# A change to a kernel

A Trainium2 kernel in raw Bass. Each change is traced through the code before it is run; then its result is given, and at the end why.

## The inputs

From the reference program:

~~~python
D_MODEL = 1024
BATCH = 1
SEQ = 256
DEPTH = 2
CHUNK = 64
Q_BLOCK = 128
SSD_HEADS = 16
SSD_HEAD_DIM = 64
SSD_INNER = SSD_HEADS * SSD_HEAD_DIM
SSD_GROUPS = 2
SSD_STATE = 128
SSD_CONV = 4
SSD_CONV_DIM = SSD_INNER + 2 * SSD_GROUPS * SSD_STATE
SB_HEADS = 8
SB_HEAD_DIM = 64
SB_WIDTH = SB_HEADS * SB_HEAD_DIM
MLA_HEADS = 8
MLA_Q_RANK = 256
MLA_KV_RANK = 128
MLA_NOPE = 64
MLA_ROPE = 32
MLA_V = 64
ROPE_THETA = 10000.0
FOX_HEADS = 8
FOX_HEAD_DIM = 64
FOX_WIDTH = FOX_HEADS * FOX_HEAD_DIM
EVEN_IN = SSD_INNER + SSD_CONV_DIM + SSD_HEADS + 3 * SB_WIDTH
EVEN_OUT = SSD_INNER + SB_WIDTH
ODD_IN = MLA_Q_RANK + MLA_KV_RANK + MLA_ROPE + 3 * FOX_WIDTH + FOX_HEADS
ODD_OUT = MLA_HEADS * MLA_V + FOX_WIDTH
MOE_GROUPS = 4
MOE_EXPERTS_PER_GROUP = 4
MOE_EXPERTS = MOE_GROUPS * MOE_EXPERTS_PER_GROUP
MOE_TOP_K = 2
MOE_FF = 256
DEEPNORM_ALPHA = (2.0 * DEPTH) ** 0.25
DEEPNORM_BETA = (8.0 * DEPTH) ** -0.25
LN_EPS = 1e-5
RMS_EPS = 1e-6
N_EVEN = (DEPTH + 1) // 2
def setup_inputs(seed=0):
    out = dict(first_inputs(seed))
    for name, value in second_inputs(seed + 1).items():
        if name != "x":
            out[name + "_2"] = value
    return out
def setup_inputs(seed=0):
    import zlib
    import numpy as np
    out = dict(_drawn_inputs(seed))
    spreads = {}
    factors = {'ev_d_skip': 6.202,
     'ev_norm_g': 2.96,
     'od_q_norm_g': 8.0,
     'od_kv_norm_g': 8.0,
     'moe_b_group': 8.0,
     'moe_b_expert': 4.306,
     'l1_da_q_norm_2': 3.183,
     'l1_da_k_norm_2': 3.714,
     'l1_da_lambda_q1_2': 2.964,
     'l1_da_lambda_q2_2': 3.185,
     'l1_da_subln_2': 3.279,
     'l1_moe_norm_2': 3.969}
    for name, (base, spread) in spreads.items():
        noise = np.random.default_rng([zlib.crc32(name.encode()), seed]).standard_normal(out[name].shape)
        drawn = base * np.exp(spread * noise) if base else spread * noise
        out[name] = __import__('jax').numpy.asarray(drawn.astype(out[name].dtype))
    for name, factor in factors.items():
        out[name] = (out[name] * factor).astype(out[name].dtype)
    return out
~~~

## The kernel

This version passes the check below. Parts that the changes do not touch are left out, as marked.

~~~python
import math
import numpy as np
import concourse.bass as bass
from concourse import mybir
F32 = mybir.dt.float32
F32R = mybir.dt.float32r
I32 = mybir.dt.int32
ALU = mybir.AluOpType
ACT = mybir.ActivationFunctionType
AX = mybir.AxisListType.X
P = 128
D = 1024
S = 256
T = S // P
DC = D // P
SSD_H, SSD_P, SSD_G, SSD_N = 16, 64, 2, 128
SSD_INNER = SSD_H * SSD_P
CONV_K = 4
# ... lines 19 to 21 left out
HD = 64
SB_W = SB_H * HD
Q_RANK, KV_RANK, NOPE, ROPE, V_DIM = 256, 128, 64, 32, 64
MLA_H = 8
MLA_K = NOPE + ROPE
OD_CF = Q_RANK + KV_RANK + ROPE + 8
FOX_H = 8
# ... lines 29 to 32 left out
DA_H = 8
ROT = 16
BLK = 256
# ... lines 36 to 38 left out
ALPHA = 4.0 ** 0.25
LN_EPS, RMS_EPS = 1e-5, 1e-6
LAMBDA_INIT = 0.8 - 0.6 * math.exp(-0.3)
NEG = -1.0e30
PW = 4096
PSLOTS = 2
# ... lines 45 to 50 left out
def piece_plan():
# ... lines 52 to 55 left out
    def columns(source, a, b):
        return add(source, "columns", a, b, (DC, b - a))
# ... lines 58 to 64 left out
    even += [("xbc", "feat", columns("ev_w_in", o + 512 * i, o + 512 * (i + 1)), 512) for i in (2, 0, 1)]
    even += [("z", "tok", columns("ev_w_in", 0, 512), 512), ("z", "tok", columns("ev_w_in", 512, 1024), 512)]
# ... lines 67 to 69 left out
    odd = [("cf", "tok", add("od_w_in", "two", o, o + 1536, (DC, OD_CF)), OD_CF),
           ("q", "feat", columns("od_w_in", o, o + 512), 512), ("k", "feat", columns("od_w_in", o + 512, o + 1024), 512)]
    up = add("od_w_q_up", "up", 0, Q_RANK, (2 * MLA_H * MLA_K + MLA_H * (NOPE + V_DIM),))
    odd.append(("v", "tok", columns("od_w_in", o + 1024, o + 1536), 512))
    odd_out = [rows("od_w_out", k) for k in range(2)]
    ends.append(len(table))
    sg = [("z", "tok", columns("l0_sg_w_in_2", 512 * i, 512 * (i + 1)), 512) for i in range(8)]
# ... lines 77 to 83 stand in the diff
            (up, spatial), ends)
def piece_array(inputs):
    flat = []
    for source, cut, a, b, _ in piece_plan()[0]:
        m = inputs[source]
        m = m[0] if source[:3] in ("ev_", "od_") else m
        if cut == "columns":
# ... lines 91 to 93 left out
        elif cut == "two":
            m = np.concatenate([m[:, :a], m[:, b:]], axis=1)
# ... lines 96 to 110 left out
def parameter_array(inputs):
# ... lines 112 to 116 left out
    parts = {
# ... lines 118 to 125 left out
        "subln": np.tile(np.tile(inputs["l1_da_subln_2"], 4).reshape(P, 4), (1, 2)), "tables": shape_tables().reshape(T, P, 40).transpose(1, 0, 2),
# ... lines 127 to 132 left out
        parts[name] = inputs[name]
    return np.concatenate([np.ascontiguousarray(parts[name]).reshape(P, -1) for name, _ in PARAMETERS], axis=1)
def build(nc, w, out):
    sems = {}
    def sem(name):
        if name not in sems:
            sems[name] = nc.alloc_semaphore(name)
        return sems[name]
# ... lines 141 to 152 left out
    ident = sb("ident", [P, P])
# ... lines 154 to 156 left out
    mask_causal = sb("mask_causal", [P, 3, P])
# ... lines 158 to 164 left out
    psum = [nc.alloc_psum_tensor(f"bank{i}", [P, 512], F32).ap() for i in range(8)]
    par, par_at = {}, 0
# ... lines 167 to 170 left out
        par[name] = ap if len(shape) == 1 else ap.rearrange("p (a b) -> p a b", a=shape[0])
# ... lines 172 to 178 left out
    even_pieces, odd_pieces, sg_pieces, da_pieces = (plans[t] for t in ("ev", "od", "sg", "da"))
    even_out, odd_out, sg_out, da_out = (outs[t] for t in ("ev", "od", "sg", "da"))
    piece_at = [0]
    for _, _, _, _, shape in piece_list:
# ... lines 183 to 187 left out
    def piece_ap(n):
        shape = piece_list[n][4]
        return piece_flat(n) if len(shape) == 1 else piece_flat(n).rearrange("p (a b) -> p a b", a=shape[0])
    FIRST_P, FIRST_O, PHASE, MIXER = {}, {}, {}, {}
# ... lines 192 to 198 left out
    FIRST_U = {"odd": 0, "dat": MLA_H + FOX_H}
    OD_BANK = (0, 2, 4, 6)
# ... lines 201 to 205 left out
    TILES = [slice(j * P, (j + 1) * P) for j in range(T)]
    def tile_wait(eng, t, j):
        eng.wait_ge(sem("h_ready"), T * (PHASE[t] - 1) + j + 1)
    def full_wait(eng, t, half, n):
        eng.wait_ge(sem(f"bank{half}_full"), FIRST_P[t] + n + 1)
    def read_wait(eng, t, half, n):
        eng.wait_ge(sem(f"bank{half}_read"), FIRST_P[t] + n)
# ... lines 213 to 215 left out
        for k, (_, _, n, _) in enumerate(plan):
            released[n] = ("pj_split", 4 * (FIRST_P[t] + k + 1))
        for k, n in enumerate(outs):
            released[n] = ("out_piece", FIRST_O[t] - MIXER[t] + k + 1) if k + 1 < len(outs) else ("out_tile", T * (MIXER[t] + 1))
    released[odd_up] = ("od_up", 4)
    released[sg_spatial] = ("sg_w_turned", 1)
    def piece_wait(eng, n):
        eng.wait_ge(sem(f"piece_landed{n % PSLOTS}"), 32 * (n // PSLOTS + n % PSLOTS))
    counts = {"dve": 0, "act": 0}
    def vlink(ins, *also):
        counts["dve"] += 1
        ins.then_inc(sem("vector_step"), 1)
        nc.vector.wait_ge(sem("vector_step"), counts["dve"])
        for s in also:
            nc.vector.sem_inc(s, 1)
    V = nc.vector
    arena_used = []
    def minus_abs(dst, x):
        return V.scalar_tensor_tensor(out=dst, in0=x, scalar=-1.0, in1=x, op0=ALU.mult, op1=ALU.min)
# ... lines 235 to 254 left out
        at = small_at[0]
# ... lines 256 to 263 left out
    def over(ap, axis, n):
        a = ap.unsqueeze(axis)
        shape = list(a.shape)
        shape[axis] = n
        return a.to_broadcast(shape)
    stats, moments = tiny(T, 2, 6), tiny(T, 2)
    sq, rstd, minus_half = tiny(T), tiny(T), tiny(1)
# ... lines 271 to 275 left out
    def root_ask_vector():
        roots["asked"] += 1
        V.sem_inc(sem("root_asked"), 1)
    def root_wait_vector():
        V.wait_ge(sem("root_found"), roots["asked"])
    def rsqrt_vector():
        root_ask_vector()
        root_wait_vector()
# ... lines 284 to 286 left out
        vlink(V.bn_aggr(out=moments[:, j, :], in_=stats[:, j]))
# ... lines 288 to 291 left out
        vlink(V.scalar_tensor_tensor(out=h[:, j, :], in0=h[:, j, :], scalar=moments[:, j, 0:1], in1=norm_vec[:, 0:D],
                                     op0=ALU.subtract, op1=ALU.mult))
    def layer_norm_end(j):
        root_wait_vector()
        vlink(V.scalar_tensor_tensor(out=h[:, j, :], in0=h[:, j, :], scalar=rstd[:, j:j + 1], in1=norm_vec[:, D:2 * D],
                                     op0=ALU.mult, op1=ALU.add), sem("h_ready"))
    def rms_begin(j):
        tile_moments(j)
        vlink(V.scalar_tensor_tensor(out=sq[:, j:j + 1], in0=moments[:, j, 0:1], scalar=moments[:, j, 0:1],
                                     in1=moments[:, j, 1:2], op0=ALU.mult, op1=ALU.add))
# ... lines 302 to 305 left out
        V.sem_inc(sem("rms_ready"), 1)
# ... lines 307 to 350 left out
        nc.tensor.matmul(bank, a_lo, b_hi, start=start, stop=False)
        nc.tensor.matmul(bank, a_hi, b_lo, start=False, stop=False)
        return nc.tensor.matmul(bank, a_hi, b_hi, start=False, stop=stop)
    pj_hi, pj_lo = parts_at("pj_hi", ffw_gu_at, DC, 512), parts_at("pj_lo", ffw_gu_at + 4 * DC * 512, DC, 512)
    xm_hi, xm_lo = parts_at("xm_hi", ffw_d_at, DC, S), parts_at("xm_lo", ffw_d_at + 4 * DC * S, DC, S)
    PLANS = {"ev": even_pieces, "od": odd_pieces, "sg": sg_pieces, "da": da_pieces}
    def x_lo_vector(t, b):
        V.wait_ge(sem("x_hi_ready"), DC // 2 * MIXER[t] + b + 1)
        cs = slice(2 * b, 2 * b + 2)
        V.tensor_tensor(xm_lo[:, cs, :], xT[:, cs, :], xm_hi[:, cs, :].bitcast(F32), ALU.subtract)\
            .then_inc(sem("x_split"), 1)
    def piece_hi_scalar(act, t, n, ks=range(4)):
        if n == len(PLANS[t]):
            return
        _, _, g, cols = PLANS[t][n]
        piece_wait(act, g)
        for k in ks:
            if n and k < 3:
                act.wait_ge(sem("pj_used"), 3 * (FIRST_P[t] + n - 1) + k + 1)
            elif n:
                full_wait(act, t, 1, n - 1)
            nc.scalar.copy(pj_hi[:, 2 * k:2 * k + 2, 0:cols], piece_ap(g)[:, 2 * k:2 * k + 2, :]).then_inc(sem("pj_hi_ready"), 1)
    def piece_lo_vector(dve, t, n, ks):
        if n == len(PLANS[t]):
            return
        _, _, g, cols = PLANS[t][n]
        for k in ks:
            dve.wait_ge(sem("pj_hi_ready"), 4 * (FIRST_P[t] + n) + k + 1)
            cs = slice(2 * k, 2 * k + 2)
            V.tensor_tensor(pj_lo[:, cs, 0:cols], piece_ap(g)[:, cs, :], pj_hi[:, cs, 0:cols].bitcast(F32),
                            ALU.subtract).then_inc(sem("pj_split"), 1)
    def project_first_tensor(pe, t, first_bank):
        _, _, _, cols = PLANS[t][0]
        for j in range(T):
            turn_tile_tensor(pe, t, j)
            for k in range(4):
                if k % 2 == 0:
                    pe.wait_ge(sem("x_split"), 4 * MIXER[t] + 2 * j + k // 2 + 1)
                if j == 0:
                    pe.wait_ge(sem("pj_split"), 4 * FIRST_P[t] + k + 1)
                for c in (2 * k, 2 * k + 1):
                    last = three_products(psum[first_bank + j][:, 0:cols], (xm_hi[:, c, TILES[j]], xm_lo[:, c, TILES[j]]),
                                          (pj_hi[:, c, 0:cols], pj_lo[:, c, 0:cols]), c == 0, c == DC - 1)
                if k == 3:
                    last.then_inc(sem(f"bank{j}_full"), 1)
                elif j:
                    last.then_inc(sem("pj_used"), 1)
# ... lines 398 to 406 left out
    def project_piece(pe, t, n, first_bank):
        for k in range(4):
            project_quarter(pe, t, n, k, first_bank)
    def project_quarter(pe, t, n, k, first_bank):
        _, kind, g, cols = PLANS[t][n]
        if n == 0:
            pe.wait_ge(sem("x_split"), DC // 2 * MIXER[t] + k + 1)
        pe.wait_ge(sem("pj_split"), 4 * (FIRST_P[t] + n) + k + 1)
        for c in (2 * k, 2 * k + 1):
            for half in range(2):
                bank = psum[first_bank + half]
                if kind == "tok":
                    rows_ = slice(half * P, (half + 1) * P)
                    last = three_products(bank[:, 0:cols], (xm_hi[:, c, rows_], xm_lo[:, c, rows_]),
                                          (pj_hi[:, c, 0:cols], pj_lo[:, c, 0:cols]), c == 0, c == DC - 1)
                else:
                    for m in range(2):
                        ws = slice((2 * half + m) * P, (2 * half + m + 1) * P)
                        last = three_products(bank[:, m * S:(m + 1) * S], (pj_hi[:, c, ws], pj_lo[:, c, ws]),
                                              (xm_hi[:, c, :], xm_lo[:, c, :]), c == 0 and m == 0, c == DC - 1 and m == 1)
                if c == DC - 1:
                    last.then_inc(sem(f"bank{half}_full"), 1)
        if k < 3:
            last.then_inc(sem("pj_used"), 1)
    def out_tensor(pe, t, mix, mixT, plan):
        pe.wait_ge(sem("mix_ready"), MIXER[t] + 1)
# ... lines 433 to 438 left out
                        pe.wait_ge(sem("mixt_read"), 2 * FIRST_O[t] + g // 4 - 1)
# ... lines 440 to 444 left out
                        last.then_inc(sem("mixt_turned"), 1)
        for k, n in enumerate(plan):
            piece_wait(pe, n)
            pe.wait_ge(sem("mixt_read"), 2 * FIRST_O[t] + 2 * k + 2)
# ... lines 449 to 456 left out
                    last.then_inc(sem("out_tile"), 1)
            if k < len(plan) - 1:
                last.then_inc(sem("out_piece"), 1)
    def out_add_vector(t, j, scale, *done):
        V.wait_ge(sem("out_tile"), T * MIXER[t] + j + 1)
        for half in range(2):
# ... lines 463 to 465 left out
    def mixed_features_vector(t, mixT, n_pieces, gain=None):
        for g in range(2 * n_pieces):
            V.wait_ge(sem("mixt_turned"), 2 * FIRST_O[t] + g + 1)
            k, c0 = g // 2, 2 * (g % 2)
            src = psum[4 + g % 2].rearrange("p (c t) -> p c t", c=2)
            dst = mixT[:, k, c0:c0 + 2, :]
            if gain is not None and k < gain.shape[1]:
                ins = V.tensor_tensor(dst, src, over(gain[:, k, c0:c0 + 2], 2, S), ALU.mult)
            else:
                ins = V.tensor_copy(dst, src)
            ins.then_inc(sem("mixt_read"), 1)
    TRI = [(0, 0), (1, 0), (1, 1)]
    def attention_tensor(pe, t, units, logits, probs, probsT, value, dv):
        U0 = FIRST_U[t]
        for u in range(units + 2):
            if u < units:
                if u >= 2:
                    pe.wait_ge(sem("at_masked"), U0 + u - 1)
                logits(u, psum[u % 2]).then_inc(sem("at_logits"), 1)
            if 1 <= u <= units:
                v = u - 1
                pe.wait_ge(sem("at_probs"), U0 + v + 1)
                if v >= 2:
                    pe.wait_ge(sem("at_probst"), U0 + v - 1)
                for i in range(3):
                    last = nc.tensor.transpose(psum[2 + v % 2][:, i * P:(i + 1) * P], probs[:, v % 2, i, :], ident)
                last.then_inc(sem("at_turned"), 1)
            if u >= 2:
                v = u - 2
                pe.wait_ge(sem("at_probst"), U0 + v + 1)
                if v >= 2:
                    pe.wait_ge(sem("at_written"), U0 + v - 1)
# ... lines 498 to 500 left out
                last.then_inc(sem("at_outputs"), 1)
    def attention_scalar(act, t, units, masked, nbias, probs, sums, probsT):
        U0 = FIRST_U[t]
        for u in range(units + 1):
            if u < units:
                act.wait_ge(sem("at_masked"), U0 + u + 1)
                if u >= 2:
                    act.wait_ge(sem("at_turned"), U0 + u - 1)
                for j, (a, b) in enumerate(((0, 1), (1, 3))):
                    ins = nc.scalar.activation(probs[:, u % 2, a:b, :], masked[:, u % 2, a:b, :], ACT.Exp,
                                               bias=nbias[:, u, j:j + 1], scale=-1.0, accum_out=sums[:, u, j:j + 1])
                ins.then_inc(sem("at_probs"), 1)
            if u >= 1:
                v = u - 1
                act.wait_ge(sem("at_turned"), U0 + v + 1)
                if v >= 2:
                    act.wait_ge(sem("at_outputs"), U0 + v - 1)
                nc.scalar.copy(probsT[:, v % 2, :, :], psum[2 + v % 2][:, 0:3 * P].rearrange("p (i t) -> p i t", i=3))\
                    .then_inc(sem("at_probst"), 1)
    def attention_vector(t, units, look, masked, nbias, sums, write):
        U0 = FIRST_U[t]
        for u in range(units + 2):
            if u < units:
                V.wait_ge(sem("at_logits"), U0 + u + 1)
                if u >= 2:
                    V.wait_ge(sem("at_probs"), U0 + u - 1)
                z = psum[u % 2][:, 0:3 * P].rearrange("p (i s) -> p i s", i=3)
                for j, (a, b) in enumerate(((0, 1), (1, 3))):
                    scale, mask = look(u, j)
                    ins = V.tensor_tensor_reduce(out=masked[:, u % 2, a:b, :], in0=z[:, a:b, :], in1=mask[:, a:b, :],
                                                 scale=scale, scalar=3.0e38, op0=ALU.add, op1=ALU.min,
                                                 accum_out=nbias[:, u, j:j + 1])
                ins.then_inc(sem("at_masked"), 1)
            if u >= 2:
                v = u - 2
                V.wait_ge(sem("at_outputs"), U0 + v + 1)
                vlink(V.reciprocal(sums[:, v, :], sums[:, v, :]))
                write(v, psum[4 + v % 2], sums[:, v, :], sem("at_written"))
    def setup_gpsimd(pool):
# ... lines 540 to 554 left out
        for i in (0, 2):
            last = select(mask_causal[:, i, :], ALU.is_ge, NEG, 1, -1)
        last.then_inc(sem("const_ready"), 1)
    def phases_gpsimd(pool):
        pool.sem_inc(sem("down_split1"), DOWN_CREDIT)
        plan = [(0, w["ln1_g"][0], w["ln1_b"][0]), (1, w["ln2_g"][0], w["ln2_b"][0]),
                (2, w["ln1_g"][1], w["ln1_b"][1]), (3, w["ln2_g"][1], w["ln2_b"][1]),
                (4, w["l0_sg_v_norm_2"][0:D], w["l0_sg_v_norm_2"][D:2 * D]), (5, w["l1_moe_norm_2"], None),
                (6, None, None), (7, None, None)]
        work = {1: "m0", 3: "m1", 5: "ff", 7: "m2"}
        both = (sq, rstd)
# ... lines 566 to 572 stand in the diff
            if a is not None:
                pool.dma_start(norm_vec[:, 0:D], bcast(a)).then_inc(sem("norm_landed"), 16)
            if b is not None:
                pool.dma_start(norm_vec[:, D:2 * D], bcast(b)).then_inc(sem("norm_landed"), 16)
            if phase in work:
# ... lines 578 to 580 left out
    ca = carver()
    xc = ca(CONV_C, S)
# ... lines 583 to 600 left out
    dt_raw, dt, dt_e, da = tiny(T, SSD_H), tiny(T, SSD_H), tiny(T, SSD_H), tiny(T, SSD_H)
# ... lines 602 to 613 left out
    def sb_slot_tensor(pe, i):
        if i < SB_H:
            if i == 0:
                pe.wait_ge(sem("const_ready"), 1)
                read_wait(pe, "ev", 0, 2)
                read_wait(pe, "ev", 1, 2)
            if i >= 2:
                pe.wait_ge(sem("sb_taken"), i - 1)
            q, kk, bank = (sbq_odd if i % 2 else sbq_even)[:, i // 2, :], sbk[:, i // 2, :], psum[4 + i % 2]
            nc.tensor.matmul(bank[:, 0:P], q[:, 0:P], kk[:, 0:P], start=True, stop=True)
            nc.tensor.matmul(bank[:, P:3 * P], q[:, P:S], kk, start=True, stop=True).then_inc(sem("sb_logits"), 1)
# ... lines 625 to 632 left out
        if i >= 3:
            v = i - 3
            pe.wait_ge(sem("sb_wt"), v + 1)
            if v == 0:
                read_wait(pe, "ev", 0, 3)
# ... lines 638 to 677 left out
        vlink(V.tensor_tensor_scan(out=late, data0=late, data1=one[:, 2 * P - 1::-1], initial=0.0, op0=ALU.mult, op1=ALU.add))
        vlink(V.tensor_tensor_scan(out=early, data0=early, data1=one[:, 2 * P - 1:P - 1:-1], initial=0.0, op0=ALU.mult,
                                   op1=ALU.add))
# ... lines 681 to 711 left out
                pe.wait_ge(sem("mixt_read"), 2)
# ... lines 713 to 740 left out
                pe.wait_ge(sem("mixt_read"), g - 1)
# ... lines 742 to 747 left out
            last.then_inc(sem("mixt_turned"), 1)
# ... lines 749 to 788 left out
        for i, (j, half) in enumerate(((1, 0), (1, 1), (0, 0), (0, 1))):
# ... lines 790 to 793 left out
        last.then_inc(sem("out_piece"), 1)
        pe.wait_ge(sem("mix_ready"), 1)
# ... lines 796 to 799 left out
            pe.wait_ge(sem("mixt_read"), 2 * k + 2)
# ... lines 801 to 804 left out
                    last.then_inc(sem("out_tile"), 1)
            if k == 1:
                last.then_inc(sem("out_piece"), 1)
    def even_evacuate_scalar(act, n):
        A, name = nc.scalar, even_pieces[n][0]
        for half in range(2):
# ... lines 811 to 865 left out
    def even_scalar(act):
        A = nc.scalar
# ... lines 868 to 901 left out
                        act.wait_ge(sem("mixt_turned"), b + 1)
                        A.copy(ev_mixT[:, 0, 2 * b:2 * b + 2, :], psum[6 + b].rearrange("p (c t) -> p c t", c=2))\
                            .then_inc(sem("mixt_read"), 1)
# ... lines 905 to 918 left out
        act.wait_ge(sem("mix_ready"), 1)
# ... lines 920 to 1013 left out
        for at in (4 * EV_N, 4 * EV_N + 1):
# ... lines 1015 to 1026 left out
                  *([sem("mix_ready")] if j else []))
        for k in (1, 2):
            for b in range(2):
                V.wait_ge(sem("mixt_turned"), 2 * k + b + 1)
# ... lines 1031 to 1037 left out
        at = carved[0]
# ... lines 1039 to 1042 left out
        at = carved[0]
# ... lines 1044 to 1075 left out
    FFS = {"m0": (0, 0, 0, MOE_GRP, 4), "m1": (16, 16, 4, MOE_GRP, 4), "ff": (32, 32, 8, 1, DENSE_FF // BLK),
# ... lines 1077 to 1089 left out
        b0, s0, _, _, nb = FFS[t]
# ... lines 1091 to 1111 left out
        last = make_step(t, u, loops, 1)
# ... lines 1113 to 1131 left out
            last = nc.tensor.transpose(psum[2][:, at:at + P], hid[:, st["par"], f * P:(f + 1) * P], ident)
# ... lines 1133 to 1157 left out
        for half in range(2):
# ... lines 1159 to 1183 left out
        for half in range(2):
# ... lines 1185 to 1216 left out
        first = make_step("ff", 0, 0, 0)
        gate_up_tensor(pe, first, x_of(first), 0)
        gate_up_tensor(pe, first, x_of(first), 1)
        last = middle(pe, "ff", 0, step, True)
# ... lines 1221 to 1293 left out
        scale = 1.0 if st["col"] is not None else rstd[:, st["tile"]:st["tile"] + 1]
# ... lines 1295 to 1300 left out
                       psum[2][:, st["par"] * BLK:(st["par"] + 1) * BLK]).then_inc(sem("hidt_hi_ready"), 1)
    def row_x_scalar(act, q):
        for half in range(2):
# ... lines 1304 to 1313 left out
        for half in range(2):
# ... lines 1315 to 1325 left out
            act.wait_ge(sem("rms_ready"), 4)
# ... lines 1327 to 1443 left out
            ins = V.scalar_tensor_tensor(out=hid[:, st["par"], :], in0=silu_buf[:, st["par"], :],
                                         scalar=rstd[:, st["tile"]:st["tile"] + 1], in1=up, op0=ALU.mult, op1=ALU.mult)
# ... lines 1446 to 1916 left out
        def logits(u, bank):
            if u < MLA_H:
                q, k = mla_qT[0:MLA_K, u, :], mla_kT[0:MLA_K, u, :]
            else:
                m = (u - MLA_H) // 2
                q, k = (foxq_odd[:, m, :], foxk_odd[:, m, :]) if u % 2 else (foxq_even[:, m, :], foxk_even[:, m, :])
            nc.tensor.matmul(bank[:, 0:P], q[:, 0:P], k[:, 0:P], start=True, stop=True)
            return nc.tensor.matmul(bank[:, P:3 * P], q[:, P:S], k, start=True, stop=True)
# ... lines 1925 to 1931 left out
    def odd_scalar(act):
        A = nc.scalar
# ... lines 1934 to 2053 left out
        def look(u, j):
            return (-MLA_K ** -0.5, mask_chunk) if u < MLA_H else (-1.0, mask_causal)
        def write(u, bank, scale, done):
            vlink(V.tensor_tensor(odd_mix[:, :, u * HD:(u + 1) * HD],
                                  bank[:, 0:T * HD].rearrange("p (j d) -> p j d", j=T), over(scale, 2, HD), ALU.mult), done)
# ... lines 2059 to 2105 left out
    def sg_vector(dve):
# ... lines 2107 to 2121 left out
        for n in range(8):
            j, g = n // 4, 2 * (n % 4)
            dve.wait_ge(sem("sg_mixed"), n + 1)
            for i in range(2):
                u = sg_mix[:, j, (g + i) * SG_C:(g + i + 1) * SG_C]
                vlink(V.scalar_tensor_tensor(out=u, in0=psum[n % 4][:, i * SG_C:(i + 1) * SG_C],
                                             scalar=par["b_spatial"][:, g + i:g + i + 1], in1=u, op0=ALU.add, op1=ALU.mult),
                      *([sem("sg_gated")] if i else []), *([sem("mix_ready")] if i and n == 7 else []))
# ... lines 2130 to 2132 left out
        gain = par["l0_ffn_norm_2"]
# ... lines 2134 to 2138 left out
        features_tile_vector("ff", 0, gain, sem("xt_tile"))
# ... lines 2140 to 2142 left out
        features_tile_vector("ff", 1, gain, sem("xt_tile"))
        x_lo_dense_vector(dve, 1)
    def x_lo_dense_vector(dve, j):
        dve.wait_ge(sem("xt_hi_ready"), j + 1)
        rest(xt_lo[:, :, TILES[j]], xT[:, :, TILES[j]], xt_hi[:, :, TILES[j]]).then_inc(sem("xt_split"), 1)
    def dense_add_vector(dve, j, half):
        _, s0, _, _, nb = FFS["ff"]
# ... lines 2150 to 2152 left out
    def dense_vector(dve):
        ff_vector(dve, "ff")
        dve.sem_inc(sem("phase_done"), 1)
        for j in range(T):
            features_tile_vector("da", j, par["l1_mix_norm_2"], sem("xt_chunks"))
# ... lines 2158 to 2162 left out
    def normed_tile_vector(j):
        root_wait_vector()
        vlink(V.scalar_tensor_tensor(out=normed[:, j, :], in0=h[:, j, :], scalar=rstd[:, j:j + 1], in1=norm_vec[:, 0:D],
                                     op0=ALU.mult, op1=ALU.mult), sem("normed"))
    def moe_second_vector(dve):
        dve.wait_ge(sem("norm_landed"), 176)
        gain = par["l1_moe_norm_2"]
        out_add_vector("da", 0, 1.0, sem("h_ready"))
        rms_begin(0)
        normed_tile_vector(0)
        out_add_vector("da", 1, 1.0, sem("h_ready"))
        dve.sem_inc(sem("phase_done"), 1)
        features_tile_vector("m2", 0, gain, sem("xt_tile"))
        rms_begin(1)
        features_tile_vector("m2", 1, gain, sem("xt_tile"))
# ... lines 2178 to 2182 left out
    MAPS = 2 * DA_H
    da_qk = ca(T, 2 * MAPS, HD)
    da_v = ca(T, D)
    da_q_even, da_q_odd, da_kT = ca(DA_H, S), ca(DA_H, S), ca(DA_H, S)
    da_mix = ca(T, D)
    da_mixT = ca(2, 4, S)
    da_masked, da_probs, da_probsT = ca(2, 3, P), ca(2, 3, P), ca(2, 3, P)
    da_first = ca(T, P)
# ... lines 2191 to 2289 stand in the diff
        vlink(V.tensor_tensor(x, rope_both, rope_cross, ALU.add), sem("da_rotated"))
    def da_setup_scalar(act):
        A = nc.scalar
        act.wait_ge(sem("da_reduced"), 1)
        A.activation(cs_sin, ang, ACT.Sin)
        A.activation(half_sin, ang, ACT.Sin, scale=0.5).then_inc(sem("da_terms"), 1)
        act.wait_ge(sem("da_reduced"), 2)
        A.activation(lam_sum, lam_sum, ACT.Exp).then_inc(sem("da_terms"), 1)
    def da_setup_vector(dve):
# ... lines 2299 to 2316 left out
        for first in (0, 64):
            vlink(V.memset(par["da_columns"][first:first + ROT], 1.0))
# ... lines 2319 to 2321 left out
        for i, name in enumerate(("da_q_norm", "da_k_norm")):
            first, second = over(par[name][:, 0:8], 1, T), over(par[name][:, 8:ROT], 1, T)
            vlink(V.tensor_tensor(da_cos[:, i, :, 0:8], cs_cos, first, ALU.mult))
            vlink(V.tensor_tensor(da_cos[:, i, :, 8:ROT], cs_cos, second, ALU.mult))
            vlink(V.scalar_tensor_tensor(out=da_sin[:, i, :, 0:8], in0=cs_sin, scalar=-1.0, in1=second,
                                         op0=ALU.mult, op1=ALU.mult))
            vlink(V.tensor_tensor(da_sin[:, i, :, 8:ROT], cs_sin, first, ALU.mult))
# ... lines 2329 to 2376 stand in the diff
        @block.sync
        def _(sp):
            for b in range(2):
                sp.dma_start(xT[:, 4 * b:4 * b + 4, :], w["x_features"][:, 4 * b:4 * b + 4, :])\
                    .then_inc(sem(f"x_landed{b}"), 16)
            for k in range(4):
                cols = slice(k * PW // 4, (k + 1) * PW // 4)
# ... lines 2384 to 2405 left out
        def _(pool):
# ... lines 2407 to 2409 left out
        def _(pe):
# ... lines 2411 to 2420 left out
        def _(act):
# ... lines 2422 to 2430 left out
        def _(dve):
# ... lines 2432 to 2445 left out
def gate_up_blocks(gate, up):
    e, d, n = gate.shape
    parts = [m.reshape(e, P, DC, n // BLK, BLK).transpose(0, 3, 1, 2, 4) for m in (gate, up)]
# ... lines 2449 to 2485 left out
~~~

## The check

Each version is built for the chip and then run in the instruction-level simulator with its race detector on. The run must end, and the outputs must be finite and agree with the reference within bounds. A version can fail by a data race, a semaphore race, a deadlock, NaN or inf, wrong values, a read of memory that it has not written, or a refusal by the build. The simulator fills memory that was never written with NaN and refuses most reads of bytes that still belong to an earlier tile. The race detector takes semaphore waits and drains, with what follows from them, as order. Queue order serves between TensorE's matmuls and transposes, except in the row-tile case below; on another engine it does not order a compute instruction's write after an earlier compute instruction's read, whatever the distance. It also counts as data races, when nothing orders them, two engines on one PSUM bank and 32-partition quadrant, reads included; two matmuls from different row tiles of one tiling mode into one bank and quadrant; and two Pool instructions in which different Q7 cores both read or both write the same 16 partitions, the cores being counted from each operand's start partition. A wait on an engine's compute instruction covers its earlier compute instructions. Most reads of SBUF or PSUM bytes last written under another tensor's name are refused, padding included.

## Change 1, to the kernel above

~~~diff
--- before.py
+++ after.py
@@ -77,7 +77,7 @@
     spatial = add("l0_sg_w_spatial_2", "groups", 0, SG_G, (SG_G, P))
     sg_out = [rows("l0_sg_w_out_2", k) for k in range(4)]
     ends.append(len(table))
-    da = [("qkv", "tok", columns("l1_da_w_qkv_2", 512 * i, 512 * (i + 1)), 512) for i in range(6)]
+    da = [(("q", "k", "v")[i // 2], "tok", columns("l1_da_w_qkv_2", 512 * i, 512 * (i + 1)), 512) for i in (0, 2, 4, 1, 3, 5)]
     da_out = [rows("l1_da_w_out_2", k) for k in range(2)]
     ends.append(len(table))
     return (table, {"ev": even, "od": odd, "sg": sg, "da": da}, {"ev": even_out, "od": odd_out, "sg": sg_out, "da": da_out},
@@ -566,7 +566,7 @@
         by_tile = [(sq[:, j:j + 1], rstd[:, j:j + 1]) for j in range(T)]
         low_rank = (c_ms.rearrange("p i j -> p (i j)"), c_rstd.rearrange("p i j -> p (i j)"))
         roots_in = {0: [*by_tile, *by_tile], 1: by_tile, 2: [low_rank, *by_tile], 3: [*by_tile, *by_tile], 4: [both, *by_tile],
-                    5: by_tile, 6: [*((da_ms[n], da_ms[n]) for n in range(4)), (da_hs_flat, da_hs_flat), *by_tile], 7: []}
+                    5: by_tile, 6: [*((da_ms[n], da_ms[n]) for n in (0, 2, 1, 3)), *((da_hs_flat[k], da_hs_flat[k]) for k in range(2)), *by_tile], 7: []}
         for phase, a, b in plan:
             if phase:
                 pool.wait_ge(sem("phase_done"), phase)
@@ -2191,99 +2191,201 @@
     da_sq = ca(T, 512)
     rope_both, rope_cross = ca(T, 8, ROT), ca(T, 8, ROT)
     da_ms = [ca(T * 8) for _ in range(4)]
-    da_hs = ca(T, DA_H)
-    da_hs_flat = da_hs.rearrange("p j h -> p (j h)")
+    da_hs = ca(2, T, DA_H // 2)
+    da_hs_flat = [da_hs[:, k].rearrange("p j h -> p (j h)") for k in range(2)]
     da_cos, da_sin = (spare[:, 64 * i:64 * (i + 1)].rearrange("p (a j r) -> p a j r", a=2, j=T) for i in range(2))
     ang, turns, half_sin, cs_cos, cs_sin = (tiny(T, 8) for _ in range(5))
     posf = tiny(T)
     lam_tmp, lam_sum = spare[:, P:2 * P].rearrange("p (a d) -> p a d", a=2), tiny(2)
     neg_lam = tiny(1)
-    def da_pair(n):
-        return 2 * (n % 3)
-    def da_turn_tensor(pe, n):
-        pe.wait_ge(sem("da_rotated"), n + 1)
+    DA_U0, DA_SQUARED, DA_TURNED = FIRST_U["dat"], 0, 0
+    DA_ROUND = {0: 0, 1: 1, 3: 2, 4: 3}
+    DA_MAPS = (0, 2, 1, 3)
+    DA_TURN = {6: 0, 11: 1, 20: 2, 23: 3}
+    DA_STEP = {12 + i: i for i in range(10)}
+    DA_OUT_BEHIND = (0, 1, 2, 3, 4, 8, 9, 9)
+    def da_turn_tensor(pe, o):
+        pe.wait_ge(sem("da_rotated"), o + 1)
+        if o == 2:
+            pe.wait_ge(sem("at_masked"), DA_U0 + 8)
+        n = DA_MAPS[o]
         for g in range(2):
-            pe.wait_ge(sem(f"da_turned_read{g}"), n)
+            pe.wait_ge(sem(f"da_turned_read{g}"), DA_TURNED + o)
             for i in range(4):
                 c, j = 4 * n + 2 * g + i // 2, i % 2
-                last = nc.tensor.transpose(psum[6 + g][:, i * P:(i + 1) * P],
+                last = nc.tensor.transpose(psum[(6, 4)[o // 2] + g][:, i * P:(i + 1) * P],
                                            da_qk[:, j, 2 * c:2 * c + 2, :].rearrange("p m d -> p (m d)"), ident)
             last.then_inc(sem("da_qk_turned"), 1)
+    def da_step_tensor(pe, first, i):
+        if i < 8:
+            u = first + i
+            for g in range(2):
+                pe.wait_ge(sem(f"da_turned_read{g}"), DA_TURNED + 2 + first // 4)
+            if i >= 2:
+                pe.wait_ge(sem("at_masked"), DA_U0 + u - 1)
+            q, k, bank = (da_q_odd if u % 2 else da_q_even)[:, u // 2, :], da_kT[:, u // 2, :], psum[4 + u % 2]
+            nc.tensor.matmul(bank[:, 0:P], q[:, 0:P], k[:, 0:P], start=True, stop=True)
+            nc.tensor.matmul(bank[:, P:3 * P], q[:, P:S], k, start=True, stop=True).then_inc(sem("at_logits"), 1)
+        if 1 <= i <= 8:
+            u = first + i - 1
+            pe.wait_ge(sem("at_probs"), DA_U0 + u + 1)
+            if u:
+                pe.wait_ge(sem("at_probst"), DA_U0 + u)
+            for b in range(3):
+                last = nc.tensor.transpose(psum[6][:, b * P:(b + 1) * P], da_probs[:, u % 2, b, :], ident)
+            last.then_inc(sem("at_turned"), 1)
+        if i >= 2:
+            u = first + i - 2
+            pe.wait_ge(sem("at_probst"), DA_U0 + u + 1)
+            if u == 0:
+                read_wait(pe, "da", 0, 3)
+                read_wait(pe, "da", 1, 3)
+            if u >= 2:
+                pe.wait_ge(sem("at_written"), DA_U0 + u - 1)
+            head = slice((u // 2) * P, (u // 2 + 1) * P)
+            for b, (j, s) in enumerate(TRI):
+                at = (u % 2) * 2 * P + j * P
+                last = nc.tensor.matmul(psum[7][:, at:at + P], da_probsT[:, u % 2, b, :], da_v[:, s, head],
+                                        start=(s == 0), stop=(s == j))
+            last.then_inc(sem("at_outputs"), 1)
+    def da_mix_turn_tensor(pe, k):
+        pe.wait_ge(sem("mix_ready"), 4 + k)
+        for b in range(2):
+            for i in range(4):
+                c, j = 2 * b + i // 2, i % 2
+                last = nc.tensor.transpose(psum[4 * k + b][:, i * P:(i + 1) * P],
+                                           da_mix[:, j, 512 * k:512 * (k + 1)].rearrange("t (p c) -> t c p", c=4)[:, c, :], ident)
+            last.then_inc(sem("mixt_turned"), 1)
+    def da_out_tensor(k, j, half, cs):
+        for c in cs:
+            last = nc.tensor.matmul(psum[2 * j + half], da_mixT[:, k, c, TILES[j]],
+                                    piece_ap(da_out[k])[:, c, half * 512:(half + 1) * 512],
+                                    start=(k == 0 and c == 0), stop=(k == 1 and c == 3))
+        return last
     def da_tensor(pe):
         t = "da"
-        project_first_tensor(pe, t, da_pair(0))
+        project_first_tensor(pe, t, 0)
         for n in range(1, 6):
-            if n >= 3:
-                read_wait(pe, t, 0, n - 2)
-                read_wait(pe, t, 1, n - 2)
-            project_piece(pe, t, n, da_pair(n))
             if n >= 2:
-                da_turn_tensor(pe, n - 2)
-        pe.wait_ge(sem("da_turned_read0"), 4)
-        pe.wait_ge(sem("da_turned_read1"), 4)
-        read_wait(pe, "da", 0, 6)
-        read_wait(pe, "da", 1, 6)
-        def logits(u, bank):
-            qq, kk = (da_q_odd if u % 2 else da_q_even)[:, u // 2, :], da_kT[:, u // 2, :]
-            nc.tensor.matmul(bank[:, 0:P], qq[:, 0:P], kk[:, 0:P], start=True, stop=True)
-            return nc.tensor.matmul(bank[:, P:3 * P], qq[:, P:S], kk, start=True, stop=True)
-        attention_tensor(pe, "dat", MAPS, logits, da_probs, da_probsT,
-                         lambda u, s: da_v[:, s, (u // 2) * P:(u // 2 + 1) * P], P)
-        out_tensor(pe, t, da_mix, da_mixT, da_out)
+                read_wait(pe, t, 0, n - 1)
+                read_wait(pe, t, 1, n - 1)
+            for k in range(4):
+                project_quarter(pe, t, n, k, 2 * (n % 2))
+                at = 4 * n + k
+                if at in DA_STEP:
+                    da_step_tensor(pe, 0, DA_STEP[at])
+                if at in DA_TURN:
+                    da_turn_tensor(pe, DA_TURN[at])
+        read_wait(pe, t, 0, 5)
+        read_wait(pe, t, 1, 5)
+        da_mix_turn_tensor(pe, 0)
+        parts = 0
+        for i in range(10):
+            da_step_tensor(pe, 8, i)
+            for _ in range(DA_OUT_BEHIND.count(i)):
+                j, half, cs = 1 - parts // 4, parts // 2 % 2, ((0, 1), (2, 3))[parts % 2]
+                if parts == 0:
+                    piece_wait(pe, da_out[0])
+                    pe.wait_ge(sem("mixt_read"), 2 * FIRST_O[t] + 2)
+                    read_wait(pe, t, 0, 6)
+                    read_wait(pe, t, 1, 6)
+                last = da_out_tensor(0, j, half, cs)
+                parts += 1
+        last.then_inc(sem("out_piece"), 1)
+        da_mix_turn_tensor(pe, 1)
+        piece_wait(pe, da_out[1])
+        pe.wait_ge(sem("mixt_read"), 2 * FIRST_O[t] + 4)
+        for j in range(T):
+            for half in range(2):
+                last = da_out_tensor(1, j, half, range(4))
+            last.then_inc(sem("out_tile"), 1)
     def da_turned_parts(n, g):
-        src = psum[6 + g].rearrange("p (c t) -> p c t", c=2)
+        o = DA_MAPS.index(n)
+        src = psum[(6, 4)[o // 2] + g].rearrange("p (c t) -> p c t", c=2)
         cs = slice(4 * (n % 2) + 2 * g, 4 * (n % 2) + 2 * g + 2)
         gain = par["da_columns"][:, n // 2:n // 2 + 1]
         if n < 2:
             return [(da_q_even[0:64, cs, :], src[0:64], gain[0:64]), (da_q_odd[64:P, cs, :], src[64:P], gain[64:P])]
         return [(da_kT[:, cs, :], src, gain)]
+    def da_step_scalar(act, first, i):
+        if i < 8:
+            u = first + i
+            act.wait_ge(sem("at_masked"), DA_U0 + u + 1)
+            if u >= 2:
+                act.wait_ge(sem("at_turned"), DA_U0 + u - 1)
+            for j, (a, b) in enumerate(((0, 1), (1, 3))):
+                ins = nc.scalar.activation(da_probs[:, u % 2, a:b, :], da_masked[:, u % 2, a:b, :], ACT.Exp,
+                                           bias=at_nbias[:, u, j:j + 1], scale=-1.0, accum_out=at_sums[:, u, j:j + 1])
+            ins.then_inc(sem("at_probs"), 1)
+        if 1 <= i <= 8:
+            u = first + i - 1
+            act.wait_ge(sem("at_turned"), DA_U0 + u + 1)
+            if u >= 2:
+                act.wait_ge(sem("at_outputs"), DA_U0 + u - 1)
+            nc.scalar.copy(da_probsT[:, u % 2, :, :], psum[6][:, 0:3 * P].rearrange("p (i t) -> p i t", i=3))\
+                .then_inc(sem("at_probst"), 1)
+    def da_evacuate_scalar(act, n):
+        A, name = nc.scalar, da_pieces[n][0]
+        b0, b1 = psum[2 * (n % 2)], psum[2 * (n % 2) + 1]
+        full_wait(act, "da", 0, n)
+        if n == 0:
+            act.wait_ge(sem("rms_ready"), 6)
+        if name == "v":
+            A.mul(da_v[:, 0, 512 * (n // 3):512 * (n // 3 + 1)], b0, rstd[:, 0:1]).then_inc(sem("bank0_read"), 1)
+            return
+        act.wait_ge(sem("da_summed"), DA_ROUND[n])
+        A.activation(da_sq[:, 0, :], b0, ACT.Square, scale=rstd[:, 0:1])
+        full_wait(act, "da", 1, n)
+        A.activation(da_sq[:, 1, :], b1, ACT.Square, scale=rstd[:, 1:2]).then_inc(sem("da_squared"), 1)
+        if name == "q":
+            for j, bank in enumerate((b0, b1)):
+                A.mul(da_qk[:, j, 8 * (n // 3):8 * (n // 3) + 8, :].rearrange("p m d -> p (m d)"), bank, rstd[:, j:j + 1])\
+                    .then_inc(sem(f"bank{j}_read"), 1)
+    def da_turned_scalar(act, o):
+        act.wait_ge(sem("da_qk_turned"), 2 * o + 1)
+        for dst, src, gain in da_turned_parts(DA_MAPS[o], 0):
+            last = nc.scalar.mul(dst, src, gain)
+        last.then_inc(sem("da_turned_read0"), 1)
     def da_scalar(act):
-        A = nc.scalar
         x_hi_tiles_scalar(act, "da")
         for n in range(6):
-            piece_hi_scalar(act, "da", n + 1)
-            full_wait(act, "da", 0, n)
-            b0, b1 = psum[da_pair(n)], psum[da_pair(n) + 1]
-            if n == 0:
-                act.wait_ge(sem("rms_ready"), 6)
-            if n < 4:
-                act.wait_ge(sem("da_summed"), n)
-                A.activation(da_sq[:, 0, :], b0, ACT.Square, scale=rstd[:, 0:1])
-                full_wait(act, "da", 1, n)
-                A.activation(da_sq[:, 1, :], b1, ACT.Square, scale=rstd[:, 1:2]).then_inc(sem("da_squared"), 1)
-            if n < 2:
-                for j, bank in enumerate((b0, b1)):
-                    A.mul(da_qk[:, j, 8 * n:8 * n + 8, :].rearrange("p m d -> p (m d)"), bank, rstd[:, j:j + 1])\
-                        .then_inc(sem(f"bank{j}_read"), 1)
-            if n >= 4:
-                A.mul(da_v[:, 0, (n - 4) * 512:(n - 3) * 512], b0, rstd[:, 0:1]).then_inc(sem("bank0_read"), 1)
-            if n >= 2:
-                act.wait_ge(sem("da_qk_turned"), 2 * (n - 2) + 1)
-                for dst, src, gain in da_turned_parts(n - 2, 0):
-                    last = A.mul(dst, src, gain)
-                last.then_inc(sem("da_turned_read0"), 1)
-        attention_scalar(act, "dat", MAPS, da_masked, at_nbias, da_probs, at_sums, da_probsT)
-        act.wait_ge(sem("mix_ready"), 4)
+            for k in range(4):
+                at = 4 * n + k
+                piece_hi_scalar(act, "da", n + 1, (k,))
+                if k == 3:
+                    da_evacuate_scalar(act, n)
+                if at in DA_STEP:
+                    da_step_scalar(act, 0, DA_STEP[at])
+                if at in DA_TURN:
+                    da_turned_scalar(act, DA_TURN[at])
+        for i in range(9):
+            da_step_scalar(act, 8, i)
+        act.wait_ge(sem("mix_ready"), 5)
         first_weights_scalar(act, "m2")
-    def da_heads_vector(dve, n):
-        dve.wait_ge(sem("da_squared"), n + 1)
-        vlink(V.tensor_reduce(out=da_ms[n], in_=da_sq.rearrange("p j (m d) -> p (j m) d", d=HD), axis=AX, op=ALU.add),
+    def da_heads_begin_vector(dve, n):
+        o = DA_ROUND[n]
+        ms = da_ms[DA_MAPS[o]]
+        dve.wait_ge(sem("da_squared"), DA_SQUARED + o + 1)
+        vlink(V.tensor_reduce(out=ms, in_=da_sq.rearrange("p j (m d) -> p (j m) d", d=HD), axis=AX, op=ALU.add),
               sem("da_summed"))
-        vlink(V.tensor_scalar(da_ms[n], da_ms[n], 1.0 / HD, RMS_EPS, ALU.mult, ALU.add))
-        rsqrt_vector()
-        maps = slice(8 * n, 8 * n + 8)
-        if n < 2:
+        vlink(V.tensor_scalar(ms, ms, 1.0 / HD, RMS_EPS, ALU.mult, ALU.add))
+        root_ask_vector()
+    def da_heads_end_vector(dve, n):
+        m = DA_MAPS[DA_ROUND[n]]
+        root_wait_vector()
+        maps = slice(8 * m, 8 * m + 8)
+        if m < 2:
             read_wait(dve, "da", 0, n + 1)
             read_wait(dve, "da", 1, n + 1)
-            vlink(V.tensor_scalar(da_ms[n], da_ms[n], -HD ** -0.5, None, ALU.mult))
+            vlink(V.tensor_scalar(da_ms[m], da_ms[m], -HD ** -0.5, None, ALU.mult))
         else:
             for j in range(T):
                 vlink(V.scalar_tensor_tensor(out=da_qk[:, j, maps, :],
-                                             in0=psum[da_pair(n) + j].rearrange("p (m d) -> p m d", d=HD),
-                                             scalar=rstd[:, j:j + 1], in1=over(da_ms[n][:, 8 * j:8 * j + 8], 2, HD),
+                                             in0=psum[2 * (n % 2) + j].rearrange("p (m d) -> p m d", d=HD),
+                                             scalar=rstd[:, j:j + 1], in1=over(da_ms[m][:, 8 * j:8 * j + 8], 2, HD),
                                              op0=ALU.mult, op1=ALU.mult), sem(f"bank{j}_read"))
         x = da_qk[:, :, maps, 0:ROT]
-        cos, sin = over(da_cos[:, n // 2], 2, 8), over(da_sin[:, n // 2], 2, 8)
+        cos, sin = over(da_cos[:, m // 2], 2, 8), over(da_sin[:, m // 2], 2, 8)
         vlink(V.tensor_tensor(rope_cross[:, :, :, 0:8], x[:, :, :, 8:ROT], sin[:, :, :, 0:8], ALU.mult))
         vlink(V.tensor_tensor(rope_cross[:, :, :, 8:ROT], x[:, :, :, 0:8], sin[:, :, :, 8:ROT], ALU.mult))
         vlink(V.tensor_tensor(rope_both, x, cos, ALU.mult))
@@ -2329,48 +2431,91 @@
         dve.wait_ge(sem("da_terms"), 2)
         vlink(V.tensor_tensor(neg_lam, lam_sum[:, 1:2], lam_sum[:, 0:1], ALU.subtract))
         vlink(V.tensor_scalar(neg_lam, neg_lam, -LAMBDA_INIT, None, ALU.add))
+    def da_mask_vector(dve, u):
+        dve.wait_ge(sem("at_logits"), DA_U0 + u + 1)
+        if u >= 2:
+            dve.wait_ge(sem("at_probs"), DA_U0 + u - 1)
+        z = psum[4 + u % 2][:, 0:3 * P].rearrange("p (i s) -> p i s", i=3)
+        for j, (a, b) in enumerate(((0, 1), (1, 3))):
+            ins = V.tensor_tensor_reduce(out=da_masked[:, u % 2, a:b, :], in0=z[:, a:b, :], in1=mask_causal[:, a:b, :],
+                                         scale=da_ms[u // 8][:, 8 * j + u % 8:8 * j + u % 8 + 1], scalar=3.0e38,
+                                         op0=ALU.add, op1=ALU.min, accum_out=at_nbias[:, u, j:j + 1])
+        ins.then_inc(sem("at_masked"), 1)
+    def da_write_vector(dve, u):
+        dve.wait_ge(sem("at_outputs"), DA_U0 + u + 1)
+        vlink(V.reciprocal(at_sums[:, u, :], at_sums[:, u, :]))
+        scale = over(at_sums[:, u, :], 2, P)
+        src = psum[7][:, (u % 2) * 2 * P:(u % 2 + 1) * 2 * P].rearrange("p (j d) -> p j d", j=T)
+        if u % 2 == 0:
+            vlink(V.tensor_tensor(da_first, src, scale, ALU.mult), sem("at_written"))
+            return
+        n = u // 2
+        head = slice(n * P, (n + 1) * P)
+        vlink(V.tensor_tensor(da_mix[:, :, head], src, scale, ALU.mult), sem("at_written"))
+        vlink(V.scalar_tensor_tensor(out=da_mix[:, :, head], in0=da_mix[:, :, head], scalar=neg_lam, in1=da_first,
+                                     op0=ALU.mult, op1=ALU.add))
+        for j in range(T):
+            vlink(V.tensor_tensor_reduce(out=da_first[:, j, :], in0=da_mix[:, j, head], in1=da_mix[:, j, head],
+                                         scale=1.0 / P, scalar=0.0, op0=ALU.mult, op1=ALU.add,
+                                         accum_out=da_hs[:, n // 4, j, n % 4:n % 4 + 1]))
+    def da_norm_begin_vector(k):
+        vlink(V.tensor_scalar(da_hs_flat[k], da_hs_flat[k], RMS_EPS, None, ALU.add))
+        root_ask_vector()
+    def da_norm_end_vector(k):
+        root_wait_vector()
+        for j in range(T):
+            y = da_mix[:, j, 512 * k:512 * (k + 1)].rearrange("p (h d) -> p h d", d=P)
+            vlink(V.scalar_tensor_tensor(out=y, in0=y, scalar=1.0 - LAMBDA_INIT, in1=over(da_hs[:, k, j, :], 2, P),
+                                         op0=ALU.mult, op1=ALU.mult), *([sem("mix_ready")] if j else []))
+    def da_turned_vector(dve, o):
+        dve.wait_ge(sem("da_qk_turned"), 2 * o + 2)
+        for dst, src, gain in da_turned_parts(DA_MAPS[o], 1):
+            last = V.tensor_scalar(dst, src, gain, None, ALU.mult)
+        last.then_inc(sem("da_turned_read1"), 1)
+    def da_values_vector(dve, n):
+        full_wait(dve, "da", 1, n)
+        vlink(V.tensor_scalar(da_v[:, 1, 512 * (n // 3):512 * (n // 3 + 1)], psum[2 * (n % 2) + 1], rstd[:, 1:2], None,
+                              ALU.mult), sem("bank1_read"))
+    def da_mixed_vector(dve, k):
+        for b in range(2):
+            dve.wait_ge(sem("mixt_turned"), 2 * (FIRST_O["da"] + k) + b + 1)
+            V.tensor_tensor(da_mixT[:, k, 2 * b:2 * b + 2, :], psum[4 * k + b].rearrange("p (c t) -> p c t", c=2),
+                            over(par["subln"][:, k, 2 * b:2 * b + 2], 2, S), ALU.mult).then_inc(sem("mixt_read"), 1)
     def da_vector(dve):
+        vlink(V.memset(da_q_even[64:P], 0.0))
+        vlink(V.memset(da_q_odd[0:64], 0.0))
+        vlink(V.memset(at_sums, 0.0))
         for n in range(6):
-            piece_lo_vector(dve, "da", n + 1, (0, 1, 2))
-            full_wait(dve, "da", 1, n)
-            if n >= 4:
-                vlink(V.tensor_scalar(da_v[:, 1, (n - 4) * 512:(n - 3) * 512], psum[da_pair(n) + 1], rstd[:, 1:2], None,
-                                      ALU.mult), sem("bank1_read"))
-            piece_lo_vector(dve, "da", n + 1, (3,))
-            if n >= 2:
-                dve.wait_ge(sem("da_qk_turned"), 2 * (n - 2) + 2)
-                for dst, src, gain in da_turned_parts(n - 2, 1):
-                    last = V.tensor_scalar(dst, src, gain, None, ALU.mult)
-                last.then_inc(sem("da_turned_read1"), 1)
-            if n < 4:
-                da_heads_vector(dve, n)
-            if n == 0:
-                vlink(V.memset(da_q_even[64:P], 0.0))
-                vlink(V.memset(da_q_odd[0:64], 0.0))
-                vlink(V.memset(at_sums, 0.0))
-        def look(u, j):
-            return da_ms[u // 8][:, 8 * j + u % 8:8 * j + u % 8 + 1], mask_causal
-        def write(u, bank, scale, done):
-            src = bank[:, 0:T * P].rearrange("p (j d) -> p j d", j=T)
-            if u % 2 == 0:
-                vlink(V.tensor_tensor(da_first, src, over(scale, 2, P), ALU.mult), done)
-            else:
-                head = slice((u // 2) * P, (u // 2 + 1) * P)
-                vlink(V.tensor_tensor(da_mix[:, :, head], src, over(scale, 2, P), ALU.mult), done)
-                vlink(V.scalar_tensor_tensor(out=da_mix[:, :, head], in0=da_mix[:, :, head], scalar=neg_lam, in1=da_first,
-                                             op0=ALU.mult, op1=ALU.add))
-                for j in range(T):
-                    vlink(V.tensor_tensor_reduce(out=da_first[:, j, :], in0=da_mix[:, j, head], in1=da_mix[:, j, head],
-                                                 scale=1.0 / P, scalar=0.0, op0=ALU.mult, op1=ALU.add,
-                                                 accum_out=da_hs[:, j, u // 2:u // 2 + 1]))
-        attention_vector("dat", MAPS, look, da_masked, at_nbias, at_sums, write)
-        vlink(V.tensor_scalar(da_hs, da_hs, RMS_EPS, None, ALU.add))
-        rsqrt_vector()
-        for j in range(T):
-            y = da_mix[:, j, :].rearrange("p (h d) -> p h d", d=P)
-            vlink(V.scalar_tensor_tensor(out=y, in0=y, scalar=1.0 - LAMBDA_INIT, in1=over(da_hs[:, j, :], 2, P),
-                                         op0=ALU.mult, op1=ALU.mult), *([sem("mix_ready")] if j else []))
-        mixed_features_vector("da", da_mixT, 2, par["subln"])
+            for k in range(4):
+                at = 4 * n + k
+                i = DA_STEP.get(at, -1)
+                if at == 12:
+                    da_values_vector(dve, n - 1)
+                if 0 <= i < 8:
+                    da_mask_vector(dve, i)
+                if k == 0 and n - 1 in DA_ROUND:
+                    da_heads_begin_vector(dve, n - 1)
+                piece_lo_vector(dve, "da", n + 1, (k,))
+                if k == 0 and n - 1 in DA_ROUND:
+                    da_heads_end_vector(dve, n - 1)
+                if i >= 2:
+                    da_write_vector(dve, i - 2)
+                if i == 9:
+                    da_norm_begin_vector(0)
+                if at == 22:
+                    da_norm_end_vector(0)
+                if at in DA_TURN:
+                    da_turned_vector(dve, DA_TURN[at])
+        da_values_vector(dve, 5)
+        da_mixed_vector(dve, 0)
+        for i in range(10):
+            if i < 8:
+                da_mask_vector(dve, 8 + i)
+            if i >= 2:
+                da_write_vector(dve, 6 + i)
+        da_norm_begin_vector(1)
+        da_norm_end_vector(1)
+        da_mixed_vector(dve, 1)
         first_weights_vector(dve, "m2")
     block = nc.Block()
     with block as block:
~~~

### Trace

1. Hunks in order.
- Plan: pieces become q0, k0, v0, q1, k1, v1 (columns 0, 2, 4, 1, 3, 5).
- `roots_in[6]`: `da_ms` order 0, 2, 1, 3, then two `da_hs_flat[k]`.
- TensorE: projection in banks `2 * (n % 2)`; turns in 6/7 (o = 0, 1) and 4/5 (o = 2, 3); logits in 4/5, probs turns in 6, outputs in halves of 7; mix turns in 0/1 and 4/5; out-projection in 0 to 3.
- ScalarE, VectorE: the same work interleaved by `at = 4 * n + k`; `da_hs` is reshaped to [2, T, 4]; `mix_ready` gets two increments.

2. Roots. VectorE asks for pieces 0, 1, 3, 4, which map through `DA_ROUND` and `DA_MAPS` to ms 0, 2, 1, 3, at `at` = 4, 8, 16, 20. `da_norm_begin_vector(0)` comes at 21 (i == 9), and (1) at the end. The Pool list has this order.

3. `mix_ready`. The old wait of 4 followed this mixer's only increment, so the count is 3 before it and `MIXER["da"]` is 3. Now k = 0 gives 4 and k = 1 gives 5, matching `4 + k` and ScalarE's 5. `out_piece` gets one increment and `out_tile` two, as `released` expects.

4. Projection banks. Piece n ≥ 2 waits for read count n − 1, so piece n − 2, on the same pair, is read. The q pieces are read by ScalarE (both counts), k by VectorE after `da_squared`, v0 by ScalarE at 11 and VectorE at 12. Could piece 3's ScalarE increment of `bank1_read` precede piece 2's? Step 0 masks at VectorE 12 just after `da_values_vector(dve, 2)`, and ScalarE's `at_masked` wait at 12 precedes its evacuation at 15. Piece 4's reads follow `read_wait(dve, "da", ·, 4)` at 16. Piece 5's `bank0_read` by ScalarE at 23 follows `da_qk_turned` 5 and `bank0_full`; TensorE's step 9 at 21 waits `at_written` 6 only, from VectorE at 19, before `da_heads_end_vector(4)` at 20. But ScalarE's `piece_hi_scalar` is empty for n + 1 = 6. TensorE's quarter at 20 waits `pj_split` only. So the order between VectorE's increment (to 5) and ScalarE's (to 6) of `bank0_read` is a question. The waiter `read_wait(pe, t, 0, 5)` comes after turn 3, which waited `da_rotated` 4, raised after piece 4's reads. The reads are covered, but whether 5 can be met by either increment stays a minor semaphore doubt.

5. Is there a cycle? Turn 0 (TensorE 6) needs VectorE 4, which needs ScalarE's evacuation at 3. Turn 1 (11) needs VectorE 8 and ScalarE 7. Piece 2's `read_wait` 1 and piece 3's `read_wait` 2 are met at ScalarE 3 and VectorE 8. Steps 0 to 9 at 12 to 21: TensorE waits mask u − 2, probs and probsT of earlier slots, and `pj_split` made in the previous piece. Turn 2 at 20 needs `da_rotated` 3 (VectorE 16), `at_masked` 8 (19), reads 2. ScalarE at 20 does step 8, then turned 2; TensorE issues them in that order. Turn 3 needs VectorE 20, which needs ScalarE 19. `da_mix_turn_tensor(pe, 0)` needs VectorE 22. Every wait points backwards.

6. Banks 6 and 7 in the first half. Step 0 waits `da_turned_read{g}` ≥ 2 + 0, so turn 1 has left both banks. Each bank 6 transpose waits `at_probst` ≥ u, the copy of u − 1. Bank 6 is safe.

7. Bank 7 holds both parities: `at = (u % 2) * 2 * P + j * P` and `src = psum[7][:, (u % 2) * 2 * P:(u % 2 + 1) * 2 * P]`. Before, consecutive units used `psum[4 + v % 2]`, two banks. TensorE's wait for unit u is `at_written` ≥ `DA_U0 + u - 1`, which covers the read of u − 2 only. Are the matmuls of unit 1 ordered against VectorE's read of unit 0?
- TensorE at 14: outputs of u = 0, `at_outputs` +1.
- VectorE at 14: mask 2, `piece_lo_vector` (4, k = 2), then `da_write_vector(0)` reads columns 0:256 of bank 7.
- TensorE at 15: quarter (3, 3) waits `pj_split` of piece 3, made by VectorE at 11. Logits 3 wait `at_masked` 2 (VectorE 13). Transpose u = 2 waits `at_probs` 3, from ScalarE after mask 2, which stands before write 0 on VectorE. Outputs u = 1 wait `at_probst` 2 and, as u < 2, no `at_written`.
No wait of TensorE reaches an instruction at or after write 0. VectorE's read waits `at_outputs` 1 only, so it is not placed after unit 1's matmuls either. The write to columns 256:512 and the read of 0:256 share bank 7 on all four quadrants. The Trainium skill, PSUM — Partial Sum Buffer, states that a TensorE write and a VectorE read collide in one bank and quadrant even at disjoint columns, and the check counts this as a data race.

8. Later trips repeat it. For u = 5 at 19, `at_written` 4 covers unit 3; `at_probs` 7 follows mask 6 at VectorE 18, before write 4. For u = 15, `at_written` 14 covers unit 13, while write 14 is unordered.

9. Accumulation in bank 7. `TRI` gives (0,0) start, (1,0) start, (1,1) add. The second start clears bits of a finished group, and the third adds on the second's columns. A start clears bits and leaves data, so the other half survives.

10. Banks 4 and 5. Logits u ≥ 2 wait mask u − 2. Turn 2 waits mask 7; turn 3 waits reads 3; second-half steps wait `2 + 8 // 4` = 4. Logits 8 and 9 follow that. Mix turn 1 follows `mix_ready` 5, after all masks. These close.

11. Mix turn 0 writes banks 0/1 after `read_wait` 5; out parts wait `mixt_read` 2 and read 6. They write bank 2j + half with start only at k = 0, c = 0; each bank has one group. The lines of `out_tensor` that fix the `(p c)` layout and the `subln` shape are left out.

12. Data indices. Units 0 to 7 use chunks 0 to 3 of q and k (pieces 0, 1), `da_ms[0]`, and `da_v` columns 0:512, ordered by read count 3. Units 8 to 15 use `da_v` 512:1024; unit 8's outputs at i = 2 follow read count 6 taken at i = 0. `da_qk` slots: piece 3 writes maps 8:16, piece 1 maps 16:24. `da_hs[:, n // 4, j, n % 4]` is fully written before each norm.

13. The moved memsets now open `da_vector`, before any wait on piece 0. What earlier used those arena bytes is in lines left out. They precede turn 0's writes through `da_rotated`.

14. Weighing. No deadlock and no illegal operand appears in the printed lines. The bank 7 conflict of step 7 lacks an ordering on every schedule and arises at slots 14 and 15, before the `bank0_read` doubt near slot 23. The forecast is a data race: unit 1's output matmuls against VectorE's read of unit 0 in bank 7.

Verdict before the run: it fails with a data race (chance of passing: 5 in 100).

### Result

The version failed with a data race.

~~~text
PsumBankConflict: PSUM bank conflict (core 0): PE WRITE(bank7) and the earlier DVE READ(bank7) both use PSUM bank 7, partitions 0-31, and nothing orders them: the earlier instruction is DVE instruction #1148 and engine PE is only synchronized with DVE instructions through #1145.
Prior Instruction I-12210 : DVE TensorTensor wait:S[vector_step]>=478 out=[dt.float32@arena_set+18688:[[22312, 128], [1, 256]]] in=[dt.float32@bank7_set:[[512, 128], [1, 256]], dt.float32@small_set+543:[[896, 128], [1, 2], [0, 128]]] op=AluOpType.mult  update:S[vector_step]++1
Current Instruction I-5762 :  PE Matmult wait:S[at_probst]>=18 out=[dt.float32@bank7_set+256:[[512, 128], [1, 128]]] in=[dt.float32@arena_set+4096:[[22312, 128], [1, 128]], dt.float32@arena_set+18304:[[22312, 128], [1, 128]]] start_tensor_calc=True stop_tensor_calc=True tile_size=(128, 128) tile_position=(0, 0) 
~~~

## Trying a fix

Step 7 of the trace found this fault. `I-5762` is unit 1's output matmul, with `at_probst` 18 and offset 256; DVE #1148, `I-12210`, is write 0's read, while PE reaches only #1145. A repair can order each read before the next unit's matmuls. The evacuation of piece 2 leaves a related count doubt.

~~~diff
--- before.py
+++ after.py
@@ -2241,6 +2241,6 @@
                 read_wait(pe, "da", 0, 3)
                 read_wait(pe, "da", 1, 3)
-            if u >= 2:
-                pe.wait_ge(sem("at_written"), DA_U0 + u - 1)
+            if u:
+                pe.wait_ge(sem("at_written"), DA_U0 + u)
             head = slice((u // 2) * P, (u // 2 + 1) * P)
             for b, (j, s) in enumerate(TRI):
@@ -2332,4 +2332,5 @@
             act.wait_ge(sem("rms_ready"), 6)
         if name == "v":
+            act.wait_ge(sem("da_rotated"), 2 * (n // 3) + 2)
             A.mul(da_v[:, 0, 512 * (n // 3):512 * (n // 3 + 1)], b0, rstd[:, 0:1]).then_inc(sem("bank0_read"), 1)
             return
~~~

Unit u now waits for write u - 1, issued by VectorE one slot earlier, so bank 7 alternates without a cycle. The `da_rotated` waits of 2 and 4 put ScalarE's third and sixth `bank0_read` increments after VectorE's second and fifth; VectorE reaches them at slots 8 and 20, before ScalarE's 11 and 23. The main risks are a fault hidden behind the first, in arena overlaps or the unprinted output layout. Chance of passing: 83 in 100.

The patched version passed the check.

The pass confirms that each unit's matmuls now follow the preceding read of bank 7; the patched version was not run on a chip. It cures the fault and gives up the overlap of those two. "issued by VectorE one slot earlier" is false for unit 8, whose write 7 comes at slot 21. For piece 5 the first hunk already supplies the order that the `da_rotated` wait gives.

## Why change 1 failed

The rule stands in the check and in the Trainium skill, PSUM — Partial Sum Buffer: two engines must be ordered per bank and quadrant, even at disjoint columns. Before the change `psum[4 + v % 2]` gave neighbouring units separate banks, so waiting for the read of unit u − 2 sufficed. By that page a chip would be harmed whenever the accesses overlap: `PSUM_COLLISION`, status 1004, wrong data read (not run).

The trace in hindsight. Step 7 decided it, and step 8's counts hold.

Step 4 is false in "waits `at_written` 6 only": step 9 (u = 7) also waits `at_probst` 8 above `DA_U0`. That wait reaches no VectorE work past slot 19, so the `bank0_read` doubt for piece 5 stood. In the patched version step 9 waits `at_written` 7, raised at VectorE slot 20 after `da_heads_end_vector`, which orders both increments even without the new `da_rotated` wait.

Step 4 also passed over an earlier pair of the same kind: ScalarE's increment for piece 2 at slot 11 and VectorE's for piece 1 at slot 8. No printed wait of the failing version orders them, yet the failing run went past the wait for 2 at slot 12 with no message on it. Whether the pair of pieces 4 and 5 would have been refused later is not run.

Steps 3, 11 and 13 rested on left-out lines (`MIXER`, the mix layout, earlier arena users). The pass settles them for the simulator, since those lines are unchanged.

To carry over. When a change folds two alternating PSUM banks into two halves of one bank on the same quadrants, recount the writer's waits: unless the other engine's read is placed after the next unit's matmuls, one of them, or a chain through other engines, must cover that engine's read of the unit just before, including on the first trips that a guard such as `if u >= 2` skips.
